# A change to a kernel

A Trainium2 kernel in raw Bass. Each change is traced through the code before it is run; then its result is given, and at the end why.

## The inputs

From the reference program:

~~~python
D_MODEL = 2048
BATCH = 1
SEQ = 512
DEPTH = 1
CHUNK = 64
D_RWKV = D_MODEL // 2
D_HGRN = D_MODEL - D_RWKV
RWKV_HEAD = 64
RWKV_HEADS = D_RWKV // RWKV_HEAD
DECAY_RANK = max(32, int(round(1.8 * D_RWKV ** 0.5 / 32)) * 32)
A_RANK = max(32, int(round(1.8 * D_RWKV ** 0.5 / 32)) * 32)
VRES_RANK = max(32, int(round(1.3 * D_RWKV ** 0.5 / 32)) * 32)
HGRN_EXPAND = 128
HGRN_HEADS = D_HGRN // HGRN_EXPAND
HGRN_HEAD_V = D_HGRN // HGRN_HEADS
RWKV_COLS = 4 * D_RWKV + DECAY_RANK + A_RANK
HGRN_COLS = 4 * D_HGRN
IN_COLS = RWKV_COLS + HGRN_COLS
ALPHA = (2 * DEPTH) ** 0.25
BETA = (8 * DEPTH) ** -0.25
LN_EPS = 1e-5
GN_EPS = 64e-5
RMS_EPS = 1e-5
LB_FLOOR = 1e-30
DEPTH_2 = 2
Q_BLOCK = 128
N_MIXERS = 2
EPS = 1e-6
A_HEADS = 16
A_NOPE = 128
A_ROPE = 64
A_QK = A_NOPE + A_ROPE
A_V = 128
A_Q_LORA = 512
A_KV_LORA = 512
A_WIDTH = A_HEADS * A_V
A_IN = A_Q_LORA + A_KV_LORA + A_ROPE + A_WIDTH
ROPE_THETA = 10000.0
B_HEADS = 8
B_HD = 128
B_V = 2 * B_HD
def setup_inputs(seed=0):
    out = dict(first_inputs(seed))
    for name, value in second_inputs(seed + 1).items():
        if name != "x":
            out[name + "_2"] = value
    return out
def setup_inputs(seed=0):
    import zlib
    import numpy as np
    out = dict(_drawn_inputs(seed))
    spreads = {}
    factors = {'w_decay_up': 8.0,
     'a0': 5.928,
     'k_k': 8.0,
     'k_a': 5.586,
     'ln_x_w': 5.898,
     'ln_x_b': 8.0,
     'g_norm_w': 4.612,
     'a_norm_2': 8.0,
     'a_q_norm_2': 8.0,
     'a_kv_norm_2': 8.0,
     'a_q_gain_2': 8.0,
     'a_k_gain_2': 8.0,
     'b_norm_2': 3.537,
     'b_q_gain_2': 6.818,
     'b_k_gain_2': 6.805,
     'b_lambda_q2_2': 11.087,
     'b_subln_2': 62.168,
     'b_lambda_k1_2': 4.473}
    for name, (base, spread) in spreads.items():
        noise = np.random.default_rng([zlib.crc32(name.encode()), seed]).standard_normal(out[name].shape)
        drawn = base * np.exp(spread * noise) if base else spread * noise
        out[name] = __import__('jax').numpy.asarray(drawn.astype(out[name].dtype))
    for name, factor in factors.items():
        out[name] = (out[name] * factor).astype(out[name].dtype)
    return out
~~~

## The kernel

This version passes the check below. Parts that the changes do not touch are left out, as marked.

~~~python
from contextlib import ExitStack
import numpy as np
import concourse.bass as bass
from concourse import mybir
ACT = mybir.ActivationFunctionType
ALU = mybir.AluOpType
AX = mybir.AxisListType
F32 = mybir.dt.float32
F32R = mybir.dt.float32r
I32 = mybir.dt.int32
P = 128
SEQ = 512
# ... lines 13 to 16 left out
CHUNK = 64
NC_R = SEQ // CHUNK
PAIRS = D_RWKV // P
# ... lines 20 to 22 left out
A_HEADS, A_NOPE, A_ROPE, A_LORA = 16, 128, 64, 512
# ... lines 24 to 54 left out
for _name, _rows in (("w0", 8), ("a0", 8), ("k_k", 8), ("k_a", 8), ("r_k", 8), ("gn_w", 8), ("gn_b", 8),
                     ("mu", 33), ("lb", 8), ("g_norm", 8)):
    R1[_name] = (sum(n for _, n in R1.values()), _rows)
N1 = sum(n for _, n in R1.values())
R2 = {}
for _name, _rows in (("ln_w", 16), ("ln_b", 16), ("a_norm", 16), ("b_norm", 16), ("q_norm", 4), ("kv_norm", 4),
                     ("q_nope", 1), ("q_rope", 1), ("k_nope", 1), ("k_rope", 1), ("b_q", 1), ("b_k", 1),
                     ("subln", 2), ("lq1", 1), ("lk1", 1), ("lq2", 1), ("lk2", 1)):
    R2[_name] = (sum(n for _, n in R2.values()), _rows)
N2 = sum(n for _, n in R2.values())
LEVELS = (2, 4, 8, 16, 32)
H_LEVELS = (64, 32, 16, 8, 4, 2, 1)
def constants():
# ... lines 68 to 79 left out
    halves = np.arange(4)[None, :] == i[:, None] // 64
    common = np.concatenate([ident, np.ones((P, P)), blocks, rot, inv_freq[i % 32][:, None],
                             np.tile(-slopes, (P, 1)), row, halves], 1)
    s, t = i[:, None] % 64, np.arange(64)[None, :]
    rwkv = [s < t, s <= t, (t % 2 == 1) & (s == t - 1), s == t]
    for m in LEVELS:
# ... lines 86 to 90 left out
    for m in H_LEVELS:
        odd = np.array([c for c in range(P) if (c // m) % 2 == 1])[None, :]
        level = (s // (2 * m) == odd // (2 * m)) & ((s // m) % 2 == 0)
# ... lines 94 to 101 left out
CR_AR, CR_PAIR, CR_EYE, CR_LEVEL = 0, 128, 192, 256
CR_RESET = CR_LEVEL + 64 * len(LEVELS)
CR_END = CR_RESET + SEQ
# ... lines 105 to 107 left out
class Steps:
    def __init__(self, sem, names):
        self.sem, self.order, self.at = sem, names.split(), 0
        self.n = len(self.order)
        assert len(set(self.order)) == self.n
    def done(self, name, turn=0):
        return turn * self.n + (self.order.index(name) + 2)
    def mark(self, name):
        assert self.order[self.at % self.n] == name, (self.order[self.at % self.n], name)
        self.at += 1
        return self.sem
    def marked_in_loop(self, n):
        self.at += n
    def so_far(self, turn=0):
        return turn * self.n + (self.at % self.n + 1)
    def after(self, turns=1):
# ... lines 124 to 135 left out
class Arena:
    def __init__(self, nc, start, end):
        self.nc, self.at, self.end = nc, start, end
    def take(self, name, cols, dtype=F32):
        t = self.nc.alloc_sbuf_tensor_at(name, [P, cols], dtype, offset=self.at)
        self.at += -(-4 * cols // 32) * 32
        assert self.at <= self.end, (name, self.at - self.end)
        return t
    def over(self, name, other_start, cols, dtype=F32):
        return self.nc.alloc_sbuf_tensor_at(name, [P, cols], dtype, offset=other_start)
def tokens(ap, width):
    return ap.rearrange("p (c t) -> p c t", t=width)
def spread(ap, n, width):
    return ap.unsqueeze(2).to_broadcast([ap.shape[0], n, width])
def repeat(ap, n):
    return ap.unsqueeze(1).to_broadcast([ap.shape[0], n, ap.shape[1]])
def halves(ap, m):
    v = ap.rearrange("p (x h m) -> p x h m", h=2, m=m)
    return v[:, :, 0, :], v[:, :, 1, :]
def build(nc, io):
    stack = ExitStack()
    with stack:
        sem = lambda name: stack.enter_context(nc.semaphore(name))
        steps_of = {"pe": [], "act": [], "dve": []}
        def steps(name, names):
            steps_of[name.split("_")[-1]].append(sem(name))
            return Steps(steps_of[name.split("_")[-1]][-1], names)
        def begin(eng, own):
# ... lines 164 to 170 stand in the diff
        par1 = fixed.take("par1", N1 + 3)
        half1 = fixed.take("half1", N1 + 3)
        par2 = fixed.take("par2", N2 + 3)
        lbs = fixed.take("lbs", 4 * 8)
        weights_at = fixed.at
        raw = fixed.take("raw_weights", SLOTS * 1024)
        w_lo = fixed.over("w_lo", weights_at, SLOTS * 1024, F32R)
        w_hi = fixed.take("w_hi", SLOTS * 1024, F32R)
        n_small = fixed.take("n_small", 72)
        x_start = fixed.at
        x_parts = [[fixed.take(f"x_{part}{g}", UNIT_KB * SEQ, F32R) for part in ("hi", "lo")] for g in range(2)]
        o_start = fixed.at
        mix = fixed.take("mix", KB * SEQ)
        stage_start = fixed.at
# ... lines 185 to 221 left out
        def load_unit(sp, unit, slot, parts):
            sp.wait_ge(w_used, unit + 1)
            for dst, src in parts:
                sp.dma_start(dst, src).then_inc(w_loaded[slot], 16)
# ... lines 226 to 264 left out
        def project(pe, unit, tile, bank, slot=0):
            for h in range(2):
# ... lines 267 to 270 left out
                for k in range(UNIT_KB):
                    b = h * UNIT_KB + k
                    mm = multiply(pe, proj[bank][:, :], hi_v[:, s, k], lo_v[:, s, k], xh[b], xl[b],
# ... lines 274 to 279 left out
        def run(gen, parts=None):
            if parts is None:
                for _ in gen:
                    pass
            else:
                for _ in range(parts):
                    next(gen, None)
        S1_PE = steps("s1_pe", " ".join(f"x{k}" for k in range(KB)) + " par1 par2")
        S1_ACT = steps("s1_act", " ".join(f"hi{k}" for k in range(KB)) + " par1 par2 half1 e_lb l_floor l_rest")
        S1_DVE = steps("s1_dve", " ".join(f"lo{k}" for k in range(KB)) +
                       " lb_max lb_d lb_sum lb_p lb lb_floor lb_rest l_floor2 l_diff")
        a1 = Arena(nc, stage_start, nc.sbuf_usable_end)
        c_rwkv = a1.take("c_rwkv", CR_END)
        lora = a1.take("lora", D_RWKV)
        stage2_start = a1.at
# ... lines 295 to 308 left out
        def load_constants(sp):
            def load(dst, src):
                sp.dma_start(dst, src).then_inc(consts_loaded, 16)
# ... lines 312 to 321 left out
            load(c_rwkv[:, :], io["c_rwkv"])
# ... lines 323 to 346 left out
        def start_act(act):
            for n in range(KB):
                act.wait_ge(S1_PE.sem, S1_PE.done(f"x{n}"))
                act.activation(x_blocks(0, n), tokens(work[n % 4][:, :], P), ACT.Copy).then_inc(S1_ACT.mark(f"hi{n}"), 1)
            act.wait_ge(S1_PE.sem, S1_PE.done("par1"))
            act.activation(par1[:, 0:N1], work[0][:, 0:N1], ACT.Copy).then_inc(S1_ACT.mark("par1"), 1)
            act.wait_ge(S1_PE.sem, S1_PE.done("par2"))
            act.activation(par2[:, 0:N2], work[1][:, 0:N2], ACT.Copy).then_inc(S1_ACT.mark("par2"), 1)
            act.wait_ge(S1_ACT.sem, S1_ACT.done("par1"))
            act.activation(half1[:, 0:N1], par1[:, 0:N1], ACT.Copy, scale=0.5).then_inc(S1_ACT.mark("half1"), 1)
# ... lines 357 to 389 left out
        RSQRT = "half_bits guess rx rh rw rv ry sx sh out_"
        def rsqrt_steps(dve, steps, turn, scratch, y, w, out, tag=""):
            n = out.shape[1]
            x, h = (scratch[:, k * n:(k + 1) * n] for k in range(2))
            done = lambda ins, name: ins.then_inc(steps.mark(tag + name), 1)
# ... lines 395 to 420 left out
            done(dve.scalar_tensor_tensor(h, h, -0.5 * 0.375 ** 3, y, ALU.mult, ALU.mult), "sh")
# ... lines 422 to 424 left out
            yield
        def rsqrt(*args):
            run(rsqrt_steps(*args))
        def tagged(tag):
            return " ".join(tag + s for s in RSQRT.split())
        lv = lambda text: " ".join(text.format(m) for m in LEVELS)
        ch = lambda text, n=NC_R: " ".join(text.format(c) for c in range(n))
        PR_PE = steps("prep_pe", "lin ss bonus inv")
        PR_ACT = steps("prep_act", "lora ta tw sq einc eneg eexc")
# ... lines 434 to 440 stand in the diff
                       " on o1 out")
        LORA_DVE = steps("lora_dve", "zero_y d s")
        lora_tanh = sem("lora_tanh")
        a2 = Arena(nc, stage2_start, nc.sbuf_usable_end)
        Y0 = 516
        y = a2.take("y", 4 * Y0)
        sh = tokens(a2.take("shifted", 4 * SEQ)[:, :], SEQ)
        ar = a2.take("ar", 2 * SEQ)[:, :].rearrange("p (c x t) -> p c x t", c=NC_R, x=2)
        b_s = a2.take("b_scaled", SEQ)
        k_s = a2.take("k_scaled", SEQ)
        nb = a2.take("tri_b", 2 * SEQ)[:, :].rearrange("p (c x t) -> p c x t", c=NC_R, x=2)
        nk = a2.take("tri_k", 2 * SEQ)[:, :].rearrange("p (c x t) -> p c x t", c=NC_R, x=2)
        v_t = a2.take("v_tok", SEQ)
        k_t = a2.take("k_tok", SEQ)
        b_t = a2.take("b_tok", SEQ)
# ... lines 456 to 459 left out
        lora_s = a2.take("lora_s", P)
        st = a2.take("state", 2 * 64)
        st_d = a2.take("state_decayed", 64)
        as_s = a2.take("as_s", 64)
        u_s = a2.take("u_s", 64)
        small = a2.take("rw_small", 7 * 8)
        ends = small[:, 48:56]
        a2b = Arena(nc, o_start + 4 * PAIRS * SEQ, stage_start)
        tri_y = a2b.take("rw_tri_y", 2 * SEQ)
# ... lines 469 to 474 stand in the diff
        y_prev = lambda j: y[:, j * Y0:j * Y0 + SEQ]
        R_, K_, V_, Z_ = range(4)
        mask_ar = c_rwkv[:, CR_AR:CR_AR + P].rearrange("p (x t) -> p x t", x=2)
# ... lines 478 to 483 stand in the diff
        def rwkv_pe(pe):
            run(rwkv_project(pe, 0, (R_, K_)))
            pe.wait_ge(lora_tanh, 1)
            part = rwkv_project(pe, 0, (V_, Z_))
            for _ in rwkv_prep_pe(pe, 0):
                run(part, 8)
            run(part)
            for i in range(PAIRS - 1):
                part = rwkv_project(pe, i + 1, (R_, K_))
# ... lines 493 to 495 left out
                part = rwkv_project(pe, i + 1, (V_, Z_))
# ... lines 497 to 518 left out
            yield
            need(PR_DVE, "rk")
            pe.matmul(work[2][:, :], head_ones, rk, start=True, stop=True).then_inc(PR_PE.mark("bonus"), 1)
            yield
            need(PR_DVE, "rsx")
            for b in range(TB):
                mm = pe.transpose(work[1][:, b * P:(b + 1) * P], sq_k[:, b * P:(b + 1) * P], ident)
            mm.then_inc(PR_PE.mark("inv"), 1)
        def rwkv_within_pe(pe, p):
# ... lines 528 to 538 stand in the diff
                        for hs in HEADS:
# ... lines 540 to 566 stand in the diff
            need = lambda steps, name: pe.wait_ge(steps.sem, steps.done(name, p))
            hold = lambda: pe.sem_inc(pe_waited, 1)
            need(RW_ACT, "Ks")
            for c in range(NC_R):
                old = slice((c % 2) * 64, (c % 2) * 64 + 64)
                hold()
                for hs in HEADS:
                    mm = pe.matmul(work[3][hs, c64(NC_R - 1)], nk[hs, c, 0], v_t[hs, c64(c)], start=True, stop=(c == 0))
                if c:
                    need(RW_DVE, f"S{c - 1}")
                    for hs in HEADS:
                        mm = pe.matmul(work[3][hs, c64(NC_R - 1)], ar[hs, c, 0], st[hs, old], start=False, stop=True)
# ... lines 579 to 582 left out
                if c == 0:
                    need(RW_ACT, "inv1")
                need(RW_DVE, f"AS{c}")
# ... lines 586 to 588 left out
                need(RW_DVE, f"U{c}")
                hold()
                if c < NC_R - 1:
                    for hs in HEADS:
                        pe.matmul(work[0][hs, 128:192], b_t[hs, c64(c)], u_s[hs, :], start=True, stop=False)
                        mm = pe.matmul(work[0][hs, 128:192], k_t[hs, c64(c)], v_t[hs, c64(c)], start=False, stop=True)
                    mm.then_inc(RW_PE.mark(f"S{c}"), 1)
                for hs in HEADS:
                    if c:
                        pe.matmul(work[3][hs, c64(c)], ar[hs, c, 1], st[hs, old], start=True, stop=False)
                    pe.matmul(work[3][hs, c64(c)], nb[hs, c, 1], u_s[hs, :], start=(c == 0), stop=False)
                    mm = pe.matmul(work[3][hs, c64(c)], nk[hs, c, 1], v_t[hs, c64(c)], start=False, stop=True)
                mm.then_inc(RW_PE.mark(f"O{c}"), 1)
            yield 8
            need(RW_DVE, "on")
            for b in range(TB):
                mm = pe.transpose(work[0][:, pair_cols(b)], g_cen[:, pair_cols(b)], ident)
            mm.then_inc(RW_PE.mark("back"), 1)
        def rwkv_act(act):
            act.wait_ge(LORA_DVE.sem, LORA_DVE.done("zero_y"))
            tile_done(act, U_LORA + 1)
            act.activation(yt(0), proj[3][:, :], ACT.Copy).then_inc(tile_free, 1)
            act.wait_ge(LORA_DVE.sem, LORA_DVE.done("s"))
            act.activation(wa[0:RANK, :], wa[0:RANK, :], ACT.Tanh).then_inc(lora_tanh, 1)
            def take_tiles(p, tiles):
                for j in tiles:
                    tile_done(act, U_RWKV + 8 * p + 2 * j + 1)
                    act.activation(yt(j), proj[j][:, :], ACT.Copy).then_inc(tile_free, 1)
# ... lines 617 to 619 left out
            take_tiles(0, (V_, Z_))
            with act.Fori(0, PAIRS - 1) as i:
# ... lines 622 to 625 left out
                for _ in rwkv_chunks_act(act, i, rwkv_prep_act(act, i + 1)):
                    take_tiles(i + 1, (V_,))
# ... lines 628 to 631 left out
            stage_end(act, 2, [(RW_ACT.sem, RW_ACT.after(PAIRS))])
        def rwkv_prep_act(act, p):
            need = lambda steps, name: act.wait_ge(steps.sem, steps.done(name, p))
            act.activation(lora_s[:, :], lora[:, bass.ds(p * P, P)], ACT.Copy).then_inc(PR_ACT.mark("lora"), 1)
# ... lines 636 to 645 left out
            yield
            need(PR_DVE, "Lx")
            act.activation(e_exc, e_exc, ACT.Exp).then_inc(PR_ACT.mark("eexc"), 1)
        def turn_heads(act, dst, bank):
            for q in range(2):
                for h in range(2):
                    ins = act.activation(dst.rearrange("p (b q d) -> p b q d", q=2, d=64)[HEADS[h], :, q],
                                         work[bank][:, :].rearrange("p (b h d) -> p b h d", h=2, d=64)[HEADS[q], :, h],
                                         ACT.Copy)
# ... lines 655 to 665 stand in the diff
                act.activation(both_heads[HEADS[h], :, h], tokens(tri_t[HEADS[h], :], 64), ACT.Copy)\
                   .then_inc(RW_ACT.mark(f"inv{h}"), 1)
        def rwkv_chunks_act(act, p, prep):
            need = lambda steps, name: act.wait_ge(steps.sem, steps.done(name, p))
            for c in range(1, NC_R - 1):
                if c in PREP_ACT_BEFORE:
                    next(prep, None)
                need(RW_DVE, f"S{c - 1}")
                old = slice((c % 2) * 64, (c % 2) * 64 + 64)
                act.activation(st_d[:, :], st[:, old], ACT.Copy, scale=ends[:, c:c + 1])\
                   .then_inc(RW_ACT.mark(f"Sd{c}"), 1)
            run(prep)
            yield
            need(RW_DVE, "gcen")
            act.activation(g_sq, g_cen, ACT.Square).then_inc(RW_ACT.mark("gsq"), 1)
            need(RW_PE, "back")
            turn_heads(act, g_out, 0).then_inc(RW_ACT.mark("back"), 1)
# ... lines 683 to 685 left out
        def rwkv_dve(dve):
            for j in range(4):
                ins = dve.memset(y[:, j * Y0:j * Y0 + 1], 0.0)
            ins.then_inc(LORA_DVE.mark("zero_y"), 1)
# ... lines 690 to 702 left out
            stage_end(dve, 2, [(RW_DVE.sem, RW_DVE.after(PAIRS))])
        def shift(dve, p, j, steps, name):
# ... lines 705 to 709 left out
            dve.scalar_tensor_tensor(sh[:, j], diff, p1("mu", 8 * j + p), yt(j), ALU.mult, ALU.add)\
               .then_inc(steps.mark("s_" + name), 1)
        def rwkv_prep_dve(dve, p):
            need = lambda steps, name: dve.wait_ge(steps.sem, steps.done(name, p))
            chain = lambda: dve.wait_ge(PR_DVE.sem, PR_DVE.so_far(p))
            done = lambda ins, name: ins.then_inc(PR_DVE.mark(name), 1)
# ... lines 716 to 718 left out
            done(dve.tensor_scalar(kk, sh[:, K_], p1("k_k", p), None, ALU.mult), "kx")
# ... lines 720 to 733 left out
            done(dve.scalar_tensor_tensor(k_mod, k_mod, 1.0, sh[:, K_], ALU.add, ALU.mult), "km")
            yield
            chain()
            done(dve.tensor_tensor_scan(log_l, c_rwkv[:, CR_RESET:CR_RESET + SEQ], log_w, 0.0, ALU.mult, ALU.add), "L")
            yield
            chain()
            done(dve.scalar_tensor_tensor(rk, sh[:, R_], h1("r_k", p), k_mod, ALU.mult, ALU.mult), "rk")
# ... lines 741 to 754 left out
            done(dve.tensor_tensor(k_s[:, :], k_mod, e_neg, ALU.mult), "K")
# ... lines 756 to 764 left out
            done(dve.tensor_tensor(b_s[:, :], a_gate, e_neg, ALU.mult), "B")
# ... lines 766 to 769 left out
                                          ALU.mult, ALU.mult), "A")
            done(dve.tensor_tensor(ar[:, :, 1, :], tokens(sh[:, R_], 64), tokens(e_inc, 64), ALU.mult), "R")
            yield
            yield from shift(dve, p, V_, PR_DVE, "v")
        def rwkv_within_dve(dve, p):
            need = lambda steps, name: dve.wait_ge(steps.sem, steps.done(name, p))
            chain = lambda: dve.wait_ge(RW_DVE.sem, RW_DVE.so_far(p))
            done = lambda ins, name: ins.then_inc(RW_DVE.mark(name), 1)
            dve.wait_ge(PR_DVE.sem, PR_DVE.after(p + 1))
# ... lines 779 to 785 stand in the diff
                                           work[banks[half]][:, :].rearrange("p (c x t) -> p c x t", c=4, x=2),
                                           mask_ar.unsqueeze(1).to_broadcast([P, 4, 2, 64]), ALU.mult),
                         f"m{name}{half}")
            chain()
            done(dve.tensor_tensor(tokens(tri_t, 64), nb[:, :, 0, :],
                                   repeat(c_rwkv[:, CR_PAIR:CR_PAIR + 64], NC_R), ALU.mult), "tt1")
            chain()
            done(dve.tensor_tensor(tokens(tri_t, 64), tokens(tri_t, 64),
                                   repeat(c_rwkv[:, CR_EYE:CR_EYE + 64], NC_R), ALU.add), "tt2")
            chain()
            done(dve.transpose(tri, tri_t), "T1")
            run(shift(dve, p, Z_, RW_DVE, "z"))
# ... lines 798 to 805 stand in the diff
                    done(dve.scalar_tensor_tensor(gate, gate, 1.0, sh[:, Z_], ALU.add, ALU.mult), "zz")
# ... lines 807 to 813 stand in the diff
                    done(dve.transpose(tri, tri_t), f"T{m}")
        def rwkv_chunks_dve(dve, p, prep):
            need = lambda steps, name: dve.wait_ge(steps.sem, steps.done(name, p))
            chain = lambda: dve.wait_ge(RW_DVE.sem, RW_DVE.so_far(p))
            done = lambda ins, name: ins.then_inc(RW_DVE.mark(name), 1)
            done(dve.memset(both_heads[HEADS[1], :, 0], 0.0), "zero0")
            done(dve.memset(both_heads[HEADS[0], :, 1], 0.0), "zero1")
            need(RW_ACT, "Ks")
            for c in range(NC_R):
                need(RW_PE, f"AS{c}")
                chain()
                done(dve.tensor_copy(as_s[:, :], work[3][:, c64(NC_R - 1)]), f"AS{c}")
# ... lines 826 to 831 left out
                if c == NC_R - 1:
# ... lines 833 to 837 left out
                else:
                    need(RW_ACT, f"Sd{c}")
# ... lines 840 to 844 left out
            need(RW_PE, f"O{NC_R - 1}")
            chain()
            done(dve.tensor_reduce(small[:, 24:32], tokens(work[3][:, :], 64), AX.X, ALU.add), "gmean")
            chain()
            done(dve.scalar_tensor_tensor(tokens(g_cen, 64), spread(small[:, 24:32], NC_R, 64), -1.0 / 64,
                                          tokens(work[3][:, :], 64), ALU.mult, ALU.add), "gcen")
            need(RW_ACT, "gsq")
            done(dve.tensor_reduce(small[:, 24:32], tokens(g_sq, 64), AX.X, ALU.add), "gvar")
            chain()
            done(dve.tensor_scalar(work[3][:, 0:8], small[:, 24:32], 1.0 / 64, GN_EPS, ALU.mult, ALU.add), "gvar2")
            rsqrt(dve, RW_DVE, p, work[3][:, 0:16], small[:, 24:32], small[:, 40:48], small[:, 32:40], "g_")
            chain()
            done(dve.tensor_tensor(tokens(g_cen, 64), tokens(g_cen, 64), spread(small[:, 32:40], NC_R, 64), ALU.mult),
                 "on")
            run(prep)
            need(RW_ACT, "back")
# ... lines 861 to 864 left out
        class OutStage:
            def __init__(self, tag, number, unit, tile, source, o_hi, o_lo):
                self.number, self.unit, self.tile = number, unit, tile
                self.source, self.o_hi, self.o_lo = source, o_hi, o_lo
                self.hi = steps(f"{tag}_hi_act", " ".join(f"hi{k}" for k in range(KB)))
                self.lo = steps(f"{tag}_lo_dve", " ".join(f"lo{k}" for k in range(KB)))
# ... lines 871 to 902 left out
        def out_split_act(act, st_, blocks):
            for k in blocks:
                act.activation(st_.o_hi[k], st_.source[:, k], ACT.Copy).then_inc(st_.hi.mark(f"hi{k}"), 1)
# ... lines 906 to 917 left out
        hl = lambda text: " ".join(text.format(m) for m in H_LEVELS)
# ... lines 919 to 921 left out
        for n, m in enumerate(H_LEVELS):
            if n + 1 < len(H_LEVELS):
                hg_steps.append(f"D{H_LEVELS[n + 1]}")
            hg_steps.append(f"Q{m} K{m}")
            hg_steps.append("att" if n == 0 else "m{0} a{0}".format(H_LEVELS[n - 1]))
        hg_steps.append("m1 a1 S1 S2 S3 ms " + RSQRT + " o1 out")
        HG_DVE = steps("hg_dve", " ".join(hg_steps))
        hgrn_consts = sem("hgrn_consts")
        a3 = Arena(nc, stage_start + 4 * UNIT_KB * SEQ, nc.sbuf_usable_end)
        assert a3.at == OUT1.o_hi_at + 4 * UNIT_KB * SEQ
# ... lines 932 to 948 left out
        HQ, HZ, HF, HI = range(4)
# ... lines 950 to 975 left out
        def hgrn_mix_pe(pe, h, before=12):
# ... lines 977 to 980 left out
            for name, src, bank in (("it", hyt[:, HI], 1), ("kd", ht[9][:, :], 2)):
# ... lines 982 to 984 left out
                for c in range(TB):
                    mm = pe.transpose(work[bank][:, c * P:(c + 1) * P], src[:, c * P:(c + 1) * P], ident)
# ... lines 987 to 991 left out
            for n, m in enumerate(H_LEVELS):
                yield 2
                need(HG_DVE, f"K{m}")
# ... lines 995 to 1025 left out
            for b in range(TB):
                mm = pe.transpose(work[3][:, b * P:(b + 1) * P], h_small[:, 4 + b:5 + b].to_broadcast([P, P]), ident)
            mm.then_inc(HG_PE.mark("inv"), 1)
        def hgrn_act(act):
            act.preload_act_table_set("natural_log_exp_and_others")
            act.dma_start(c_hgrn[:, :], io["c_hgrn"]).then_inc(hgrn_consts, 16)
            def take_tiles(h):
                for j in range(4):
                    tile_done(act, U_HGRN + 8 * h + 2 * j + 1)
                    if j == HI:
                        for q, out in enumerate(straight_and_back(hyt[:, j])):
                            ins = act.activation(out, in_pairs(proj[j][:, :])[:, :, q], ACT.Copy)
                    else:
                        ins = act.activation(hyt[:, j], proj[j][:, :], ACT.Copy)
                    ins.then_inc(tile_free, 1)
# ... lines 1041 to 1047 left out
        def hgrn_mix_act(act, h, split=lambda n: None):
# ... lines 1049 to 1060 left out
            act.activation(flat(o_hi4[:, bass.ds(h, 1), :]), flat(mix_v[:, bass.ds(h, 1), :]), ACT.Copy)\
# ... lines 1062 to 1077 left out
            step("it", i_t[:, :], work[1][:, :], ACT.Copy)
# ... lines 1079 to 1084 left out
            for n, m in enumerate(H_LEVELS):
                need(HG_DVE, f"D{m}")
                d_even, d_odd = halves(de[n % 2][:, :], m)
                e_even, e_odd = halves(work[n % 2][:, :], m)
                act.activation(e_odd, d_odd, ACT.Exp)
                step(f"E{m}", e_even, d_even, ACT.Exp, scale=-1.0)
                if n == 0:
                    need(HG_PE, "kd")
                    step("kd", kd_t[:, :], work[2][:, :], ACT.Copy)
                    split(1)
            need(HG_PE, "O3")
            step("o", t[7], work[0][:, :], ACT.Copy)
# ... lines 1097 to 1105 left out
        def hgrn_mix_dve(dve, h, split=lambda blocks: None):
            need = lambda steps, name: dve.wait_ge(steps.sem, steps.done(name, h))
            chain = lambda: dve.wait_ge(HG_DVE.sem, HG_DVE.so_far(h))
            done = lambda ins, name: ins.then_inc(HG_DVE.mark(name), 1)
# ... lines 1110 to 1115 left out
            for q, out in enumerate(straight_and_back(t[2])):
                ins = dve.tensor_tensor(out, in_pairs(t[1])[:, :, q], in_pairs(hyt[:, HF])[:, :, q], ALU.subtract)
            done(ins, "lsn")
# ... lines 1119 to 1132 left out
            ends = tokens(t[4], P)[:, :, P - 1:P].to_broadcast([P, TB, P])
# ... lines 1134 to 1137 left out
            for q, left in enumerate(straight_and_back(t[7])):
                ins = dve.tensor_tensor(in_pairs(t[9])[:, :, q], in_pairs(t[2])[:, :, q], left, ALU.mult)
            done(ins, "kd")
            chain()
            done(dve.tensor_tensor(t[5], sig[:, 0:SEQ], t[6], ALU.mult), "qh")
            def differences(n):
# ... lines 1144 to 1146 left out
                done(dve.tensor_tensor(tokens(de[n % 2][:, :], 2 * m), b,
                                       b[:, :, m - 1:m].to_broadcast([P, SEQ // (2 * m), 2 * m]), ALU.subtract), f"D{m}")
            def add_level(n):
# ... lines 1150 to 1152 left out
                done(dve.tensor_tensor(tokens(masked[:, :], P), tokens(work[2 + n % 2][:, 0:SEQ // 2], P),
                                       repeat(c_hgrn[:, CH_LEVEL + P * n:CH_LEVEL + P * (n + 1)], TB // 2), ALU.mult),
                     f"m{m}")
                _, odd = halves(att[:, :], m)
# ... lines 1157 to 1159 left out
            for n, m in enumerate(H_LEVELS):
# ... lines 1161 to 1169 left out
                for q, e in enumerate(straight_and_back(work[n % 2][:, :])):
                    ins = dve.tensor_tensor(blocks(tokens(ke[n % 2][:, :], P), m, q), blocks(in_pairs(t[2])[:, :, q], m, q),
# ... lines 1172 to 1208 left out
        STRIP = 32
        def strip(bank, row):
            return bank[row * STRIP:(row + 1) * STRIP, :]
        def row_sums(pe, bank, row, block, left=None, first=True, last=True):
            left = ones[:, 0:STRIP] if left is None else left
# ... lines 1214 to 1337 left out
        MLA_BANK = lambda j: (j + 1) % 4
# ... lines 1339 to 1387 left out
        def lat_act(act):
            pos = io["positions_2"]
            act.dma_start(pos_i[:, :], pos.to_broadcast([P, SEQ])).then_inc(pos_loaded, 16)
            act.dma_start(pos_col_i[:, :], pos.rearrange("a (b t) -> t (a b)", t=P), allow_slow_non_contiguous=True)\
               .then_inc(pos_loaded, 16)
            for k in range(KB):
# ... lines 1394 to 1396 left out
                act.activation(xh[k], mix_v[:, k], ACT.Copy, scale=p2("a_norm", k)).then_inc(LN_ACT.mark(f"hi{k}"), 1)
# ... lines 1398 to 1402 left out
            act.activation(r_all[:, :], work[1][:, :], ACT.Copy).then_inc(LN_ACT.mark("rinv"), 1)
# ... lines 1404 to 1418 left out
            act.activation(ss_rope[:, :], work[0][:, 0:TB], ACT.Copy).then_inc(POS_ACT.mark("ssp"), 1)
# ... lines 1420 to 1431 left out
        def latent_high(act, blocks):
            for k in blocks:
                act.wait_ge(LN2_DVE.sem, LN2_DVE.done(f"n{k}"))
                act.activation(lat_hi[:, k], normed(k), ACT.Copy).then_inc(LN2_ACT.mark(f"hi{k}"), 1)
        def lat_dve(dve):
            chain = lambda: dve.wait_ge(LN_DVE.sem, LN_DVE.so_far())
            done = lambda ins, name: ins.then_inc(LN_DVE.mark(name), 1)
# ... lines 1439 to 1442 left out
            done(dve.tensor_tensor(n_small[:, 16:20], md, md, ALU.mult), "mm")
# ... lines 1444 to 1482 left out
            done = lambda ins, name: ins.then_inc(POS.mark(name), 1)
# ... lines 1484 to 1515 left out
            def scaled(dst, unit, bank):
                tile_done(dve, unit)
                dve.tensor_tensor(dst, bank[:, :], r_all[:, :], ALU.mult).then_inc(tile_free, 1)
# ... lines 1519 to 1570 left out
        def latent_norm(dve, x, name):
            chain = lambda: dve.wait_ge(LN2_DVE.sem, LN2_DVE.so_far())
            done = lambda ins, step: ins.then_inc(LN2_DVE.mark(step), 1)
# ... lines 1574 to 1590 left out
        def lat_weights(sp):
            gates_at = 2 * A_LORA + A_ROPE
            out_weights(sp, GATES, a_w_in[:, gates_at:gates_at + D_MODEL])
            for h in range(2):
                slot = (U_KPE + h) % SLOTS
                src = a_w_in[h * 1024:(h + 1) * 1024, 2 * A_LORA:2 * A_LORA + A_ROPE]\
# ... lines 1597 to 1617 left out
        def take_m(name):
            at = a8.at
# ... lines 1620 to 1644 left out
        def mla_weights(sp):
            q_up = io["a_w_q_up_2"].rearrange("a k c -> (a k) c")
            kv_up = io["a_w_kv_up_2"].rearrange("a k c -> (a k) c")
            with sp.Fori(0, A_HEADS // 2) as i:
                slot = lambda j: (U_MLA + j) % SLOTS
                cols = lambda w, c, n: w[:, bass.ds(c, n)].rearrange("(k p) c -> p k c", p=P)
# ... lines 1651 to 1656 left out
                for h in range(2):
                    at = slot(2 + h) * 1024
# ... lines 1659 to 1788 left out
        def mla_heads_act(act, p, split=lambda blocks: None):
# ... lines 1790 to 1795 left out
            act.activation(m_e[0][:, :], work[2][:, :], ACT.Copy).then_inc(MA_ACT.mark("rows"), 1)
            split(range(3, 4))
            def take_values(h):
                act.wait_ge(tile_free, T_MLA + 7 * p + 5 + h)
                tile_done(act, U_MLA + 4 * p + UNIT_OF[5 + h])
                act.activation(m_vr[h][:, :], proj[MLA_BANK(5 + h)][:, :], ACT.Copy).then_inc(tile_free, 1)
            take_values(0)
            high = lambda out, x, name: act.activation(out, x, ACT.Copy).then_inc(MA_ACT.mark(name), 1)
# ... lines 1804 to 1808 left out
            for h in range(2):
                need(MA_PE, f"vt{h}")
                act.activation(m_vt[h][:, :], work[h][:, :], ACT.Copy).then_inc(MA_ACT.mark(f"vt{h}"), 1)
# ... lines 1812 to 1832 left out
        def mla_dve(dve):
            take_q_and_k(dve, 0, range(4))
            for h in range(2):
                dve.memset(kr_lo[h][HEADS[1 - h], :].bitcast(F32), 0.0).then_inc(kr_zeroed, 1)
# ... lines 1837 to 1840 left out
        def take_tile(dve, p, j):
# ... lines 1842 to 1847 left out
            dst = (m_q[0], m_q[1], m_qg, m_k[0], m_k[1])[j][:, :]
            if j == 2:
                dve.wait_ge(MA_ACT.sem, MA_ACT.done("sq2", p))
                ins = dve.tensor_scalar(dst, proj[MLA_BANK(j)][:, :], p2("q_rope"), None, ALU.mult)
            else:
                ins = dve.tensor_copy(dst, proj[MLA_BANK(j)][:, :])
            ins.then_inc(tile_free, 1)
# ... lines 1855 to 1857 left out
        def mla_heads_dve(dve, p, take_next, split=lambda blocks: None):
            need = lambda steps, name: dve.wait_ge(steps.sem, steps.done(name, p))
            chain = lambda: dve.wait_ge(MA_DVE.sem, MA_DVE.so_far(p))
            done = lambda ins, name: ins.then_inc(MA_DVE.mark(name), 1)
# ... lines 1862 to 1977 left out
        def norm_b_high(act, blocks):
            for k in blocks:
                act.activation(xh[k], mix_v[:, k], ACT.Copy, scale=p2("b_norm", k)).then_inc(NB_ACT.mark(f"hi{k}"), 1)
# ... lines 1981 to 2156 left out
        def diff_act(act):
            pos = io["positions_2"]
            act.dma_start(d_pos_i[:, :], pos.to_broadcast([P, SEQ])).then_inc(dpos_loaded, 16)
# ... lines 2160 to 2162 left out
            act.activation(d_r[:, :], work[1][:, :], ACT.Copy).then_inc(NB_ACT.mark("rinv"), 1)
# ... lines 2164 to 2176 left out
        def diff_heads_act(act, p, before_scores=lambda: None, split=lambda k: None):
# ... lines 2178 to 2183 left out
            act.activation(d_vt[:, 0:SEQ], work[2][:, :], ACT.Copy).then_inc(DI_ACT.mark("rows"), 1)
# ... lines 2185 to 2188 left out
            for c in range(2):
                act.activation(dq_hi[c][:, :], d_q[c][:, :], ACT.Copy).then_inc(DI_ACT.mark(f"hq{c}"), 1)
# ... lines 2191 to 2194 left out
            for c in range(2):
                need(DI_DVE, f"k{c}")
                act.activation(dk_hi[c][:, :], d_k[c][:, :], ACT.Copy).then_inc(DI_ACT.mark(f"hk{c}"), 1)
            before_scores()
            gate_tanh_of(1)
            for k in dpipe:
# ... lines 2201 to 2210 left out
                if 1 <= k <= TB:
# ... lines 2212 to 2214 left out
                    act.activation(d_pt[:, :], work[2][:, :], ACT.Copy).then_inc(DI_ACT.mark(f"pT{k - 1}"), 1)
                if k >= 2:
                    need(DI_PE, f"V{k - 2}")
                    act.activation(tokens(d_v[:, :], SEQ)[:, :, (k - 2) * P:(k - 1) * P], tokens(work[3][:, 0:256], P),
                                   ACT.Copy).then_inc(DI_ACT.mark(f"o{k - 2}"), 1)
# ... lines 2220 to 2222 left out
        def diff_dve(dve):
# ... lines 2224 to 2226 left out
            done = lambda ins, name: ins.then_inc(DP_DVE.mark(name), 1)
# ... lines 2228 to 2262 left out
        def diff_heads_dve(dve, p, before_scores=lambda: None, behind_scores=lambda: None):
            need = lambda steps, name: dve.wait_ge(steps.sem, steps.done(name, p))
            chain = lambda: dve.wait_ge(DI_DVE.sem, DI_DVE.so_far(p))
            done = lambda ins, name: ins.then_inc(DI_DVE.mark(name), 1)
            gate = lambda x: flat(mix2_v[:, bass.ds(2 * p + x, 1), :])
            rs, nsl = d_small[:, 0:16], d_small[:, 48:56]
            def take(j, dst):
                chain()
                tile_done(dve, U_DIFF + 16 * p + 2 * j + 1)
                dve.tensor_tensor(dst, proj[j % 4][:, :], d_r[:, :], ALU.mult).then_inc(tile_free, 1)
# ... lines 2273 to 2346 left out
        def out3_pe(pe):
            def back(i):
# ... lines 2349 to 2367 left out
        def out3_act(act):
            out_split_act(act, OUT3, range(AHEAD3[-1][1], KB))
            with act.Fori(0, KB // 4) as i:
                for b in range(TB):
                    act.wait_ge(OT_PE.sem, OT_PE.done(f"t{b}", i))
                    cols = bass.ds(4 * P * i, 4 * P)
                    act.activation(y_tok_v[:, b, cols], work[b][:, :], ACT.Copy).then_inc(OT_ACT.mark(f"b{b}"), 1)
# ... lines 2375 to 2391 left out
        def _(sp):
# ... lines 2393 to 2411 left out
        def _(pool):
            split_weights(pool)
        @block.tensor
        def _(pe):
# ... lines 2416 to 2426 left out
        def _(act):
# ... lines 2428 to 2438 left out
        def _(dve):
# ... lines 2440 to 2466 left out
~~~

## The check

Each version is built for the chip and then run in the instruction-level simulator with its race detector on. The run must end, and the outputs must be finite and agree with the reference within bounds. A version can fail by a data race, a semaphore race, a deadlock, NaN or inf, wrong values, a read of memory that it has not written, or a refusal by the build. The simulator fills memory that was never written with NaN and refuses most reads of bytes that still belong to an earlier tile. The race detector takes semaphore waits and drains, with what follows from them, as order. Queue order serves between TensorE's matmuls and transposes, except in the row-tile case below; on another engine it does not order a compute instruction's write after an earlier compute instruction's read, whatever the distance. It also counts as data races, when nothing orders them, two engines on one PSUM bank and 32-partition quadrant, reads included; two matmuls from different row tiles of one tiling mode into one bank and quadrant; and two Pool instructions in which different Q7 cores both read or both write the same 16 partitions, the cores being counted from each operand's start partition. A wait on an engine's compute instruction covers its earlier compute instructions. Most reads of SBUF or PSUM bytes last written under another tensor's name are refused, padding included.

## Change 1, to the kernel above

~~~diff
--- before.py
+++ after.py
@@ -164,7 +164,8 @@
             for s in own:
                 eng.sem_inc(s, 1)
         proj = [stack.enter_context(nc.psum_tensor(f"proj{b}", [P, 512], F32)) for b in range(4)]
-        work = [stack.enter_context(nc.psum_tensor(f"work{b}", [P, 512], F32)) for b in range(4)]
+        works = stack.enter_context(nc.psum_tensor("work", [P, 4 * 512], F32))
+        work = [works[:, 512 * b:512 * (b + 1)] for b in range(4)]
         base = -(-nc.sbuf_base // 64) * 64
         fixed = Arena(nc, base, nc.sbuf_usable_end)
         common = fixed.take("common", C_END + 3)
@@ -434,7 +435,7 @@
         PR_DVE = steps("prep_dve", "d_k s_k kx d_r s_r a lw kt km L rk Lx ss " + RSQRT + " rsx K kkn kka B ends A R d_v s_v")
         RW_PE = steps("rw_pe", "AB0 AB1 AK0 AK1 Bs Vs Ks " + lv("Y{0} X{0}") + " " +
                       ch("AS{0} U{0} S{0} O{0}", NC_R - 1) + " AS7 U7 O7 back")
-        RW_ACT = steps("rw_act", "Bs Vs Ks tz inv0 inv1 " + " ".join(f"Sd{c}" for c in range(1, NC_R - 1)) + " gsq back")
+        RW_ACT = steps("rw_act", "Bs Vs over2 Ks tz " + " ".join(f"over{m}" for m in LEVELS[1:]) + " inv0 inv1 " + " ".join(f"Sd{c}" for c in range(1, NC_R - 1)) + " gsq back")
         RW_DVE = steps("rw_dve", "bv mB0 mB1 mK0 mK1 tt1 tt2 T1 d_z s_z " +
                        lv("Y{0} X{0} T{0}").replace("Y2", "Y2 zz").replace(f" T{LEVELS[-1]}", "") + " zero0 zero1 " +
                        ch("AS{0} U{0} S{0}", NC_R - 1) + " AS7 U7 gmean gcen gvar gvar2 " + tagged("g_") +
@@ -469,6 +470,7 @@
         tri, y_m = tri_y[:, 0:SEQ], tri_y[:, SEQ:2 * SEQ]
         tri_t, g_cen, g_out, g_sq, rk = (a2b.take(f"rw_{n}", SEQ)[:, :] for n in
                                          ("tri_t", "g_cen", "g_out", "g_sq", "rk"))
+        tri_over = a2b.take("rw_tri_over", SEQ // 4)
         both_heads = tri_y[:, :].rearrange("p (c h t) -> p c h t", h=2, t=64)
         HEADS = (slice(0, 64), slice(64, 128))
         yt = lambda j: y[:, j * Y0 + 1:j * Y0 + 1 + SEQ]
@@ -478,6 +480,9 @@
         c32 = lambda c: slice(c * 32, (c + 1) * 32)
         pair_cols = lambda b: slice(b * P, (b + 1) * P)
         c64 = lambda c: slice(c * 64, (c + 1) * 64)
+        Y_BANKS, X_BANKS, NC_H = (0, 1), (2, 3), NC_R // 2
+        in_banks = lambda banks, cols: works[:, :].rearrange("p (b c) -> p b c", c=512)\
+            [:, banks[0]:banks[1] + 1, 0:cols]
         def rwkv_project(pe, p, tiles):
             for j in tiles:
                 yield from project(pe, U_RWKV + 8 * p + 2 * j, T_RWKV + 4 * p + j, j, U_RWKV + 2 * j)
@@ -528,11 +533,11 @@
             need = lambda steps, name: pe.wait_ge(steps.sem, steps.done(name, p))
             hold = lambda: pe.sem_inc(pe_waited, 1)
             yield 8
-            for name, left, banks in (("AB", b_s, (3, 1)), ("AK", k_s, (0, 2))):
+            for name, left, banks in (("AB", b_s, (1, 0)), ("AK", k_s, (2, 3))):
                 for half in range(2):
-                    if name == "AB":
+                    if name == "AB" and half == 0:
                         need(PR_DVE, "R")
-                    elif half == 0:
+                    elif name == "AB":
                         need(RW_DVE, "bv")
                     hold()
                     for c in range(4 * half, 4 * half + 4):
@@ -540,27 +545,36 @@
                             mm = pe.matmul(work[banks[half]][hs, (c % 4) * P:(c % 4 + 1) * P],
                                            left[hs, c * 64:(c + 1) * 64], ar[hs, c], start=True, stop=True)
                     mm.then_inc(RW_PE.mark(f"{name}{half}"), 1)
-            for name, src, bank, free in (("Bs", b_s, 0, "mK0"), ("Vs", sh[:, V_], 3, "mB0"), ("Ks", k_s, 1, "mB1")):
+            for name, src, bank, free in (("Bs", b_s, 1, "mB0"), ("Vs", sh[:, V_], 0, "mB1"), ("Ks", k_s, 2, "mK0")):
                 need(RW_DVE, free)
                 for b in range(TB):
                     mm = pe.transpose(work[bank][:, pair_cols(b)], src[:, pair_cols(b)], ident)
                 mm.then_inc(RW_PE.mark(name), 1)
             yield 4
-            need(RW_ACT, "Bs")
+            need(RW_ACT, "Vs")
             for m in LEVELS:
                 need(RW_DVE, f"T{m // 2}")
                 hold()
-                for c in range(NC_R):
-                    for hs in HEADS:
-                        mm = pe.matmul(work[0][hs, c64(c)], nb[hs, c, 0], tri[hs, c64(c)], start=True, stop=True)
+                for c in range(NC_H):
+                    for q in range(2):
+                        for h, hs in enumerate(HEADS):
+                            n = NC_H * q + c
+                            mm = pe.matmul(work[Y_BANKS[q]][HEADS[h ^ 1 ^ q], c64(c)], nb[hs, n, 0], tri[hs, c64(n)],
+                                           start=True, stop=True)
                 mm.then_inc(RW_PE.mark(f"Y{m}"), 1)
                 yield 2
+                if m == LEVELS[0]:
+                    need(RW_ACT, "Ks")
+                need(RW_ACT, f"over{m}")
                 need(RW_DVE, f"Y{m}")
                 hold()
-                for c in range(NC_R):
-                    for hs in HEADS:
-                        _, odd = halves(tri_t[hs, c64(c)], m)
-                        mm = pe.matmul(work[2][hs, c32(c)], y_m[hs, c64(c)], odd, start=True, stop=True)
+                for c in range(NC_H):
+                    for q in range(2):
+                        for h, hs in enumerate(HEADS):
+                            at = HEADS[h ^ 1 ^ q]
+                            _, odd = halves(tri_t[hs, c64(NC_H + c)], m)
+                            mm = pe.matmul(work[X_BANKS[q]][hs, c32(c)], y_m[at, c64(NC_H * q + c)],
+                                           odd if q else tri_over[at, c32(c)], start=True, stop=True)
                 mm.then_inc(RW_PE.mark(f"X{m}"), 1)
                 yield 2
         def rwkv_chunks_pe(pe, p, prep, before_state=2):
@@ -655,11 +669,21 @@
             return ins
         def rwkv_within_act(act, p):
             need = lambda steps, name: act.wait_ge(steps.sem, steps.done(name, p))
-            for name, dst, bank in (("Bs", b_t[:, :], 0), ("Vs", v_t[:, :], 3), ("Ks", k_t[:, :], 1)):
+            def odd_blocks_over(m, ready):
+                need(RW_DVE, ready)
+                for h, hs in enumerate(HEADS):
+                    _, odd = halves(tri_t[hs, 0:SEQ // 2], m)
+                    ins = act.activation(tri_over[HEADS[1 - h], :].rearrange("p (x m) -> p x m", m=m), odd, ACT.Copy)
+                ins.then_inc(RW_ACT.mark(f"over{m}"), 1)
+            for name, dst, bank in (("Bs", b_t[:, :], 1), ("Vs", v_t[:, :], 0), ("Ks", k_t[:, :], 2)):
+                if name == "Ks":
+                    odd_blocks_over(LEVELS[0], "tt2")
                 need(RW_PE, name)
                 turn_heads(act, dst, bank).then_inc(RW_ACT.mark(name), 1)
             need(RW_DVE, "s_z")
             act.activation(gate, sh[:, Z_], ACT.Tanh, scale=0.5).then_inc(RW_ACT.mark("tz"), 1)
+            for m in LEVELS[1:]:
+                odd_blocks_over(m, f"X{m // 2}")
         def rwkv_inverses_act(act, p):
             act.wait_ge(RW_DVE.sem, RW_DVE.done(f"X{LEVELS[-1]}", p))
             for h in range(2):
@@ -779,7 +803,7 @@
             need(PR_PE, "bonus")
             chain()
             done(dve.tensor_tensor(bonus, sh[:, V_], work[2][:, :], ALU.mult), "bv")
-            for name, dst, banks in (("B", nb, (3, 1)), ("K", nk, (0, 2))):
+            for name, dst, banks in (("B", nb, (1, 0)), ("K", nk, (2, 3))):
                 for half in range(2):
                     need(RW_PE, f"A{name}{half}")
                     done(dve.tensor_tensor(dst[:, 4 * half:4 * half + 4],
@@ -798,8 +822,11 @@
             for n, m in enumerate(LEVELS):
                 need(RW_PE, f"Y{m}")
                 chain()
-                done(dve.tensor_tensor(tokens(y_m, 64), tokens(work[0][:, :], 64),
-                                       repeat(c_rwkv[:, CR_LEVEL + 64 * n:CR_LEVEL + 64 * (n + 1)], NC_R), ALU.mult),
+                by_banks = lambda v: v.rearrange("p (q c t) -> p q c t", q=2, t=64)
+                done(dve.tensor_tensor(by_banks(y_m),
+                                       in_banks(Y_BANKS, SEQ // 2).rearrange("p q (c t) -> p q c t", t=64),
+                                       c_rwkv[:, CR_LEVEL + 64 * n:CR_LEVEL + 64 * (n + 1)].unsqueeze(1).unsqueeze(1)
+                                       .to_broadcast([P, 2, NC_H, 64]), ALU.mult),
                      f"Y{m}")
                 if n == 0:
                     need(RW_ACT, "tz")
@@ -807,7 +834,8 @@
                 need(RW_PE, f"X{m}")
                 _, odd = halves(tri_t, m)
                 chain()
-                done(dve.tensor_tensor(odd, odd, work[2][:, 0:SEQ // 2].rearrange("p (x m) -> p x m", m=m),
+                odd = odd.rearrange("p (q x) m -> p q x m", q=2)
+                done(dve.tensor_tensor(odd, odd, in_banks(X_BANKS, SEQ // 4).rearrange("p q (x m) -> p q x m", m=m),
                                        ALU.add), f"X{m}")
                 if m < LEVELS[-1]:
                     chain()
~~~

### Trace

1. Hunks in order.
 - `works` replaces four one-bank tensors `work0..3`; `work[b]` becomes a 512-column slice of it.
 - `RW_ACT` gains `over2` before `Ks`, and `over4 .. over32` before `inv0`.
 - `tri_over`, 128 F32 columns, joins arena `a2b`.
 - `Y_BANKS=(0,1)`, `X_BANKS=(2,3)`, `NC_H=4` and `in_banks` are new.
 - PE: AB goes to banks 1 and 0, AK to 2 and 3; the Bs/Vs/Ks transposes to 1, 0, 2. Y uses banks 0 and 1, X uses banks 2 and 3, with crossed heads for q=0.
 - ACT: `odd_blocks_over` copies odd columns of `tri_t` to the other head's partitions; the turn banks follow.
 - DVE: mask banks follow; the Y and X reads each span two banks.

2. Space. `a2b` runs from `o_start + 4*PAIRS*SEQ` to `stage_start`. `mix` is 16·512·4 = 32768 bytes, less 16384, leaving 16384. `tri_y` takes 4096, five tensors take 10240, and `tri_over` takes 512: 14848 in all. It fits. PSUM stays at 4 + 4 banks, and each slice is exactly 2048 bytes.

3. Are the new DVE operands legal? `in_banks(Y_BANKS, 256)` gives [P,2,256], viewed as [P,2,4,64]. The mask is [P,2,4,64] with two zero steps. The kept mask operation already has three free dims, `[P, 4, 2, 64]`. For X, m=2 gives `odd` as [P,2,64,2] and PSUM as [P,2,64,2]; m=32 gives [P,2,4,32] on both sides. The Trainium skill says trn2 allows one instruction to read several PSUM banks. Each operation has only one PSUM tensor input. These are legal.

4. Is the head crossing right? Take h=0, q=0, c=1. `nb[0:64, 1]` and `tri[0:64, c64(1)]` write bank 0, partitions 64–127, columns 64–127. DVE places that in `y_m[64:128, 64:128]`; the level mask rows come from `i % 64`, so both heads have the same rows. X reads `y_m[64:128, c64(1)]` with `tri_over[64:128, c32(1)]`, which ACT filled from `tri_t[0:64]`. It writes bank 2, partitions 0–63, the correct head. For q=1, c=3 the chunk is 7 and `at` equals `hs`, with `odd` taken from `c64(7)`. The DVE add puts bank 3 into the second 256 columns. The values agree.

5. Row tiles. In bank 0, partitions 64–127 receive only row tile 0 during Y, and 0–63 only row tile 64. Bank 1 is uncrossed. For X, bank 2 is crossed and bank 3 uncrossed. Inside one phase no bank and quadrant is written from two row tiles. Between phases, Y{m} waits for `T{m // 2}` and X{m} for DVE `Y{m}`, with DVE having waited for the preceding matmuls. That holds.

6. `tri_over` ordering. `over2` waits for `tt2`. For m=4 the ACT copy waits for DVE `X2`, which itself waited for PE `X2`, the last reader of the old contents. PE X4 has `need(RW_ACT, "over4")`, so the new contents are present. DVE X4, which rewrites the odd columns ACT read, waits for PE X4. m=32 repeats this with X16. Both halves and all 128 columns are written before any read. Next turn, `tt2` lies after DVE's wait for PE X32. No race here.

7. Does the extra waiting close a cycle? ACT `Ks` now comes after `tt2`; `tt2` needs the AB/AK products and no `Ks`. DVE Y2 needs PE Y2, which needs ACT `Vs`, before `over2`. PE X2 needs `Ks` and `over2`. ACT then does `tz` after `s_z`, before DVE's `zz`. No cycle appears, and the marks follow the string order `Bs Vs over2 Ks tz over4`.

8. Entry into the phase. AB0 into bank 1 keeps the `R` wait that AB1 had there. AB1 into bank 0 waits for `bv`, as AK0 did; `bv` is after the previous turn's DVE `need(RW_ACT, "back")`, which covers ACT's read of bank 0. AK0 into bank 2 is after `bv`, the bonus reader. AK1 into bank 3 is after DVE's group-norm work in bank 3. Bs waits for `mB0` (bank 1), Vs for `mB1` (bank 0), Ks for `mK0` (bank 2). Y2 overwrites banks 1 and 0 after ACT `Vs`, which is after `Bs`. X2 takes bank 2 after ACT `Ks`; bank 3's reader `mK1` precedes `T1`. All covered.

9. Exit from the phase. The last X, m=32, writes banks 2 and 3, and DVE reads `in_banks(X_BANKS, SEQ // 4)`: bank 3, columns 0–127, all four quadrants. Which PE instruction next touches bank 3? `rwkv_chunks_pe` opens with `need(RW_ACT, "Ks")` and at c=0 goes `hold()` then `pe.matmul(work[3][hs, c64(NC_R - 1)], nk[hs, c, 0], v_t[...])`, columns 448–511 of bank 3. Does any wait cover DVE's X32? `Ks` was marked before X2 even started, so it proves nothing. `hold()` is only `pe.sem_inc(pe_waited, 1)`, an increment. `need(RW_DVE, f"S{c - 1}")` stands under `if c:` and is skipped at c=0. `need(RW_ACT, "inv1")`, which would imply X32 through `rwkv_inverses_act`, comes after this matmul.

10. Was this bank free before? Previously X lived in bank 2 alone, while bank 3 had last been used by the Vs transpose, read by ACT `Vs`, which `Ks` covers. The early `Ks` wait was enough then; moving half of X into bank 3 leaves it short. Disjoint columns do not help: the Trainium skill's PSUM page guards by bank × quadrant and counts a write against a read as a collision.

11. Could something between the two generators order them? After X32 there is only `yield 2`. Lines 493 to 495 and 497 to 518 are left out. The visible project work concerns weights and `tile_free`, and no printed wait there names `RW_DVE` X32. Nothing printed closes the gap. At turn 0, a middle turn and turn 7 the same code pair recurs. DVE's X32 starts only when PE X32 completes, and PE goes on towards bank 3 without waiting for it, so overlap is possible too.

12. Remaining: in bank 2 after X32, prep's bonus matmul is behind `need(PR_DVE, "rk")`; chunk work in bank 0 at `S0` is behind `U0`. Those are ordered after DVE's X32 or Y32.

13. Weighing: arithmetic, space, operand shapes and the new `tri_over` handshake hold. One fault remains: DVE's X32 read of bank 3 and the c=0 matmul into bank 3 have no order between them. The forecast is a data race in the form of a PSUM bank conflict, first met at the start of turn 0's chunks. Only an unseen wait in the omitted `rwkv_pe` lines could save it.

Verdict before the run: it fails with a data race (chance of passing: 6 in 100).

### Result

The version failed with a data race.

~~~text
PsumBankConflict: PSUM bank conflict (core 0): DVE READ(work) and the earlier PE WRITE(work) both use PSUM bank 7, partitions 0-31, and nothing orders them: the earlier instruction is PE instruction #618 and engine DVE is only synchronized with PE instructions through #611.
Prior Instruction I-2467 :  PE Matmult out=[dt.float32@work_set+1984:[[2048, 64], [1, 64]]] in=[dt.float32@v_tok_75_set:[[512, 64], [1, 64]], dt.float32@tri_k_74_set:[[1024, 64], [1, 64]]] start_tensor_calc=True stop_tensor_calc=True tile_size=(64, 64) tile_position=(0, 0) 
Current Instruction I-14337 : DVE TensorTensor wait:S[rw_dve]>=R[DVE_tmp_14334] out=[dt.float32@rw_tri_t_98_set+32:[[512, 128], [64, 8], [1, 32]]] in=[dt.float32@rw_tri_t_98_set+32:[[512, 128], [64, 8], [1, 32]], dt.float32@work_set+1024:[[2048, 128], [512, 2], [1, 128]]] op=AluOpType.add  update:S[rw_dve]++1
~~~

## Trying a fix

Step 9 found this. `work_set+1984` is 3·512 + 448, the c=0 output in `work[3]`; the DVE add reads two banks from `work_set+1024`. PE must wait for DVE's last `X` before its first chunk matmul, because `Ks` is marked too early.

~~~diff
--- before.py
+++ after.py
@@ -582,4 +582,5 @@
             hold = lambda: pe.sem_inc(pe_waited, 1)
             need(RW_ACT, "Ks")
+            need(RW_DVE, f"X{LEVELS[-1]}")
             for c in range(NC_R):
                 old = slice((c % 2) * 64, (c % 2) * 64 + 64)
~~~

The wait stands before the first `hold()` and matmul, so bank 3 is written only after DVE's X32 read. X32 needs PE X32, already issued, and nothing from the chunks, so no cycle appears. No mark or `pe_waited` increment is added; `rwkv_inverses_act` already waits for the same count. The remaining risk is a bank user in left-out lines, such as those of the next pair's preparation, that the first error hid. Chance of passing: 88 in 100.

The patched version passed the check.

The run confirms that one added wait is enough for the check; the patched version was not run on a chip. It cures the fault: PE's first write into bank 3 now follows the DVE read that shares it. It gives up only the overlap of that read with PE's start on the chunks. Moving the `need(RW_ACT, "inv1")` wait ahead of the c=0 matmul would also give the order, with ACT's copies in the path (not run).

## Why change 1 failed

The deciding rule, in the Trainium skill's PSUM page and in the message, goes by bank × quadrant, so disjoint columns do not help. Before the change X used bank 2 alone, and bank 3's last reader, ACT `Vs`, was covered by `Ks`. A chip would be harmed where the two overlap: `PSUM_COLLISION`, status 1004, wrong read data (not run).

The trace in hindsight. The forecast was right. Step 9 decided it, and step 10 correctly said what protected bank 3 before. The deciding steps hold. Recounted: 14848 of 16384 bytes, the operand shapes, the head crossing at chunks 1 and 7, and the mark order. Step 11 rested on left-out lines holding no wait; the message settles that. Step 12 also rests on left-out lines, since the `lin` and `ss` work and the chunks' `AS` and `U` products are not wholly printed. The trace named no second fault, and none showed once the wait was added. The patched version keeps the head crossing, the `tri_over` handshake, the two-bank operands and the bank layout of the change, which settles those for the check only.

To carry over. When a change spreads a phase's PSUM output over a further bank, take that bank's last reader in the phase and find the wait that stands before the next phase's first write there. An earlier wait that covered the bank's former user need not cover the new one. Disjoint columns within one quadrant do not help; different quadrants of the bank do not conflict.
